# A change to a kernel

A Trainium2 kernel in Tile. Each change is traced through the code before it is run; then its result is given, and at the end why.

## The inputs

From the reference program:

~~~python
D_MODEL = 2048
BATCH = 1
SEQ = 512
DEPTH = 1
RG_WIDTH = D_MODEL // 2
RG_BLOCKS = 16
RG_BLOCK_DIM = RG_WIDTH // RG_BLOCKS
RG_CONV = 4
RG_C = 8.0
ATTN_HEADS = 8
ATTN_HEAD_DIM = 64
ATTN_V_DIM = 2 * ATTN_HEAD_DIM
ATTN_QK_WIDTH = ATTN_HEADS * 2 * ATTN_HEAD_DIM
ATTN_WIDTH = ATTN_HEADS * ATTN_V_DIM
MIX_WIDTH = RG_WIDTH + ATTN_WIDTH
IN_WIDTH = 2 * RG_WIDTH + 2 * ATTN_QK_WIDTH + ATTN_WIDTH
IN_SPLITS = (RG_WIDTH, 2 * RG_WIDTH, 2 * RG_WIDTH + ATTN_QK_WIDTH, 2 * RG_WIDTH + 2 * ATTN_QK_WIDTH)
D_FF = 5632
FFN_CONV = 3
Q_BLOCK = 128
DEEPNORM_ALPHA = (2.0 * DEPTH) ** 0.25
DEEPNORM_BETA = (8.0 * DEPTH) ** -0.25
LN_EPS = 1e-5
RMS_EPS = 1e-5
kernel_name = "hymba_rglru_diffattn_alibi_convffn_deepnorm"
_drawn_inputs = setup_inputs
def setup_inputs(seed: int = 0) -> dict:
    key = jax.random.key(seed)
    ks = jax.random.split(key, 24)
    f32 = jnp.float32
    nrm = lambda k, shape, s: jax.random.normal(k, shape, f32) * s
    a0 = jax.random.uniform(ks[9], (DEPTH, RG_WIDTH), f32, minval=0.9, maxval=0.999)
    return {
        "x": jax.random.normal(ks[0], (BATCH, SEQ, D_MODEL), f32),
        "w_in": nrm(ks[1], (DEPTH, D_MODEL, IN_WIDTH), D_MODEL ** -0.5),
        "rg_conv_w": nrm(ks[2], (DEPTH, RG_CONV, RG_WIDTH), RG_CONV ** -0.5),
        "rg_conv_b": nrm(ks[3], (DEPTH, RG_WIDTH), 0.01),
        "rg_gate_a_w": nrm(ks[4], (DEPTH, RG_BLOCKS, RG_BLOCK_DIM, RG_BLOCK_DIM), RG_BLOCK_DIM ** -0.5),
        "rg_gate_a_b": nrm(ks[5], (DEPTH, RG_WIDTH), 0.01),
        "rg_gate_x_w": nrm(ks[6], (DEPTH, RG_BLOCKS, RG_BLOCK_DIM, RG_BLOCK_DIM), RG_BLOCK_DIM ** -0.5),
        "rg_gate_x_b": nrm(ks[7], (DEPTH, RG_WIDTH), 0.01),
        "rg_lambda": jnp.log(a0) - jnp.log1p(-a0),
        "lam_q1": nrm(ks[10], (DEPTH, ATTN_HEAD_DIM), 0.1),
        "lam_k1": nrm(ks[11], (DEPTH, ATTN_HEAD_DIM), 0.1),
        "lam_q2": nrm(ks[12], (DEPTH, ATTN_HEAD_DIM), 0.1),
        "lam_k2": nrm(ks[13], (DEPTH, ATTN_HEAD_DIM), 0.1),
        "subln_g": 1.0 + nrm(ks[14], (DEPTH, ATTN_V_DIM), 0.02),
        "w_out": nrm(ks[15], (DEPTH, MIX_WIDTH, D_MODEL), MIX_WIDTH ** -0.5 * DEEPNORM_BETA),
        "ln_mix_g": 1.0 + nrm(ks[16], (DEPTH, D_MODEL), 0.02),
        "ln_mix_b": nrm(ks[17], (DEPTH, D_MODEL), 0.02),
        "w_up": nrm(ks[18], (DEPTH, D_MODEL, 2 * D_FF), D_MODEL ** -0.5),
        "ffn_conv_w": nrm(ks[19], (DEPTH, FFN_CONV, 2 * D_FF), FFN_CONV ** -0.5),
        "ffn_conv_b": nrm(ks[20], (DEPTH, 2 * D_FF), 0.01),
        "w_down": nrm(ks[21], (DEPTH, D_FF, D_MODEL), D_FF ** -0.5 * DEEPNORM_BETA),
        "ln_ffn_g": 1.0 + nrm(ks[22], (DEPTH, D_MODEL), 0.02),
        "ln_ffn_b": nrm(ks[23], (DEPTH, D_MODEL), 0.02),
    }
def setup_inputs(seed=0):
    import zlib
    import numpy as np
    out = dict(_drawn_inputs(seed))
    spreads = {}
    factors = {'rg_conv_b': 23.838,
     'rg_gate_a_b': 200.0,
     'rg_gate_x_b': 187.259,
     'lam_q1': 8.0,
     'subln_g': 8.0,
     'ln_mix_g': 2.768,
     'ln_mix_b': 2.697,
     'ffn_conv_b': 8.0,
     'ln_ffn_g': 22.619,
     'ln_ffn_b': 23.016,
     'rg_gate_a_w': 3.454}
    for name, (base, spread) in spreads.items():
        noise = np.random.default_rng([zlib.crc32(name.encode()), seed]).standard_normal(out[name].shape)
        drawn = base * np.exp(spread * noise) if base else spread * noise
        out[name] = __import__('jax').numpy.asarray(drawn.astype(out[name].dtype))
    for name, factor in factors.items():
        out[name] = (out[name] * factor).astype(out[name].dtype)
    return out
~~~

## The kernel

This version passes the check below.

~~~python
import math
from contextlib import ExitStack
import concourse.bass as bass
import concourse.tile as tile
from concourse import mybir
from concourse._compat import with_exitstack
from concourse.bass_utils import run_bass_kernel_spmd as _run
from concourse.masks import make_identity
F32 = mybir.dt.float32
F32R = mybir.dt.float32r
AF = mybir.ActivationFunctionType
ALU = mybir.AluOpType
PSUM = bass.MemoryType.PSUM
P = 128
S = 512
D = 2048
KT = D // P
RG = 1024
RGT = RG // P
H = 8
DH = 64
QB = S // P
DFF = 5632
FT = DFF // P
CHUNKS = [20, 20, 4]
ALPHA = 2.0 ** 0.25
LN_EPS = 1e-5
RMS_EPS = 1e-5
LAM_INIT = 0.8 - 0.6 * math.exp(-0.3 * 0)
NEG = -3.4028234663852886e38
C_CONVW = 0
C_CONVB = C_CONVW + RGT * 4
C_BA = C_CONVB + RGT
C_BX = C_BA + RGT
C_LAM = C_BX + RGT
C_SUB = C_LAM + RGT
C_G1 = C_SUB + 1
C_B1 = C_G1 + KT
C_G2 = C_B1 + KT
C_B2 = C_G2 + KT
C_FW = C_B2 + KT
C_FB = C_FW + 2 * FT * 3
C_LQ = C_FB + 2 * FT
NC_ = C_LQ + 4 * DH
A_BUFS = 60
T_BUFS = 12
RAW_BUFS = 3
RAW_UP = 5
W_BUFS = 3
TK = 0.65
LAG = 5.0
WARM = 7
HALF = S // 2
AHEAD = 5
PLAN = [
    ("v", 0), ("qk", 0), ("x", 0), ("x", 1), ("rec", 0), ("qk", 1), ("g", 0), ("g", 1),
    ("qk", 2), ("x", 2), ("x", 3), ("rec", 1), ("qk", 3), ("g", 2), ("g", 3),
    ("v", 1), ("qk", 4), ("x", 4), ("x", 5), ("rec", 2), ("qk", 5), ("x", 6), ("x", 7),
    ("rec", 3), ("qk", 6), ("qk", 7), ("g", 4), ("g", 5), ("g", 6), ("g", 7),
]
PLAIN = 4
PRODUCTS = ["p1", "p5", "p6", "p2", "p7", "p3", "p4"]
POOL_DT = [2, 5, 8, 11, 14]
DVE_DT = [3, 7, 11, 15]
ORDER = [8, 9, 10, 11, 12, 13, 0, 1, 2, 3, 4, 5, 14, 15, 6, 7]
def f32(ap):
    return ap.bitcast(F32)
@with_exitstack
def trunk_kernel(ctx, tc, xT, w_qkg, w_v, gate_w, w_out0, w_out, w_up0, w_up, w_down, consts, out):
    nc = tc.nc
    const = ctx.enter_context(tc.tile_pool(name="const", bufs=1))
    wp = ctx.enter_context(tc.tile_pool(name="wp", bufs=1))
    act = ctx.enter_context(tc.tile_pool(name="act", bufs=1))
    tmp = ctx.enter_context(tc.tile_pool(name="tmp", bufs=1))
    early = ctx.enter_context(ExitStack())
    rawp = early.enter_context(tc.tile_pool(name="rawp", bufs=1))
    att = early.enter_context(tc.tile_pool(name="att", bufs=1))
    dram = ctx.enter_context(tc.tile_pool(name="dram", bufs=1, space=bass.MemoryType.DRAM))
    psum = ctx.enter_context(tc.tile_pool(name="psum", bufs=1, space=PSUM))
    def bank():
        return psum.tile([P, S], F32, tag="ps", bufs=8, name="ps")
    def a_tile(dt=F32R, name="a"):
        return act.tile([P, S], dt, tag="a", bufs=A_BUFS, name=name)
    def t_tile(dt=F32, name="t"):
        return tmp.tile([P, S], dt, tag="t", bufs=T_BUFS, name=name)
    def small(n, name="sm"):
        return tmp.tile([P, n], F32, tag="sm", bufs=16, name=name, padded_shape=[P, 8])
    def split(src, hi=None, lo=None, mk=a_tile):
        hi = mk(F32R, "hi") if hi is None else hi
        lo = mk(F32R, "lo") if lo is None else lo
        nc.scalar.activation(hi, src, AF.Copy)
        nc.vector.tensor_tensor(lo, src, f32(hi), ALU.subtract)
        return hi, lo
    def mm3(ps, w, x, first, last, onto=False):
        for n, (a, b) in enumerate(((w[0], x[0]), (w[0], x[1]), (w[1], x[0]))):
            nc.tensor.matmul(
                ps, a, b, start=first and n == 0, stop=last and n == 2, skip_group_check=onto
            )
    def mm2(ps, w, x, first, last, onto=False):
        n = ps.shape[-1] // 2
        steps = [(ps, w[0], x), (ps[:, :n], w[1], x[:, :n])]
        for k, (o, a, b) in enumerate(reversed(steps) if last else steps):
            nc.tensor.matmul(
                o, a, b, start=first and k == 0, stop=last and k == 1, skip_group_check=onto
            )
    clock = [0.0]
    side = []
    def spawn(gen, delay):
        side.append([clock[0] + delay, gen])
    def tick(us):
        clock[0] += us
        for task in list(side):
            while task[0] <= clock[0]:
                try:
                    task[0] = clock[0] + next(task[1])
                except StopIteration:
                    side.remove(task)
                    break
    class Weights:
        def __init__(self):
            self.srcs, self.raws, self.parts = [], [], []
            self.pool, self.bufs, self.hold = rawp, RAW_BUFS, False
        def push(self, srcs, keep=False):
            self.srcs.extend((src, keep) for src in srcs)
        def push_tile(self, w, keep=False):
            self.push([w[:, n * 1024 : (n + 1) * 1024] for n in range(2)], keep)
        def raw(self):
            return self.pool.tile([P, 1024], F32, tag="raw", bufs=self.bufs, name="raw")
        def pair(self):
            return [
                wp.tile([P, 1024], F32R, tag=f"w{z}", bufs=W_BUFS, name=f"w{z}") for z in ("hi", "lo")
            ]
        def load(self, upto=RAW_BUFS):
            while self.srcs and len(self.raws) < upto and not self.hold:
                raw = self.raw()
                src, keep = self.srcs.pop(0)
                n = src.shape[-1]
                nc.sync.dma_start(raw[:, :n], src)
                self.raws.append((raw, n, keep))
        def split(self):
            raw, n, keep = self.raws.pop(0)
            halves = []
            if not keep:
                pair = self.pair()
            for i in range(n // 512):
                c = slice(i * 512, (i + 1) * 512)
                to = [None, None] if keep else [z[:, c] for z in pair]
                halves.append(split(raw[:, c], *to))
            self.parts.append(halves)
        def take(self):
            self.load()
            while self.raws and len(self.parts) < 2:
                self.split()
                self.load()
            return self.parts.pop(0)
    W = Weights()
    cst = const.tile([P, NC_], F32, name="cst")
    def col(i, n=1):
        return cst[:, i : i + n]
    ident = const.tile([P, P], F32, name="ident")
    ones = const.tile([P, P], F32, name="ones")
    ones_r = const.tile([P, P], F32R, name="ones_r")
    eps_ln = const.tile([P, 1], F32, name="eps_ln")
    eps_rms = const.tile([P, 1], F32, name="eps_rms")
    ndist = const.tile([P, S + P], F32, name="ndist")
    nlam = const.tile([P, 1], F32, name="nlam")
    subg = const.tile([P, 1], F32, name="subg")
    c8 = const.tile([P, RGT], F32, name="c8")
    nc8 = const.tile([P, RGT], F32, name="nc8")
    def constants():
        make_identity(nc, ident)
        nc.vector.memset(ones, 1.0)
        nc.vector.tensor_copy(ones_r, ones)
        nc.vector.memset(eps_ln, LN_EPS)
        nc.vector.memset(eps_rms, RMS_EPS)
        ndi = t_tile(mybir.dt.int32, "ndi")
        nc.gpsimd.iota(ndi, pattern=[[1, S]], base=-(S - P), channel_multiplier=-1)
        nc.gpsimd.tensor_copy(ndist[:, :S], ndi)
        nc.gpsimd.memset(ndist[:, S:], NEG)
        nc.gpsimd.affine_select(
            out=ndist[:, S - P : S],
            in_=ndist[:, S - P : S],
            compare_op=ALU.is_ge,
            fill=NEG,
            base=0,
            pattern=[[-1, P]],
            channel_multiplier=1,
        )
        lam_p = small(2, "lam_p")
        lprod = t_tile(F32, "lprod")
        for i in range(2):
            o = C_LQ + 2 * i * DH
            nc.vector.tensor_tensor(
                lprod[:, i * DH : (i + 1) * DH], col(o, DH), col(o + DH, DH), ALU.mult
            )
            nc.vector.reduce_sum(
                lam_p[:, i : i + 1], lprod[:, i * DH : (i + 1) * DH], axis=mybir.AxisListType.X
            )
        lam_e = small(2, "lam_e")
        nc.scalar.activation(lam_e, lam_p, AF.Exp)
        nc.vector.tensor_tensor(nlam, lam_e[:, 1:2], lam_e[:, 0:1], ALU.subtract)
        nc.vector.tensor_scalar_add(nlam, nlam, -LAM_INIT)
        nc.vector.tensor_scalar_mul(subg, col(C_SUB), 1.0 - LAM_INIT)
        lam = col(C_LAM, RGT)
        labs = small(RGT, "labs")
        nc.scalar.activation(labs, lam, AF.Abs)
        u = small(RGT, "u")
        nc.scalar.activation(u, labs, AF.Exp, scale=-1.0)
        den = small(RGT, "den")
        nc.vector.tensor_scalar_add(den, u, 2.0)
        nc.vector.reciprocal(den, den)
        s_ = small(RGT, "s")
        nc.vector.tensor_tensor(s_, u, den, ALU.mult)
        s2 = small(RGT, "s2")
        nc.vector.tensor_tensor(s2, s_, s_, ALU.mult)
        poly = small(RGT, "poly")
        nc.vector.memset(poly, 1.0 / 19.0)
        for k in range(17, 0, -2):
            nc.vector.tensor_tensor(poly, poly, s2, ALU.mult)
            nc.vector.tensor_scalar_add(poly, poly, 1.0 / k)
        nc.vector.tensor_tensor(poly, poly, s_, ALU.mult)
        lmin = small(RGT, "lmin")
        nc.vector.tensor_scalar(lmin, lam, 0.0, 8.0, ALU.min, ALU.mult)
        nc.vector.scalar_tensor_tensor(c8, poly, -16.0, lmin, ALU.mult, ALU.add)
        nc.vector.tensor_scalar_mul(nc8, c8, -1.0)
    mix = [None] * KT
    x = [None] * KT
    warm = t_tile(F32R, "warm")
    nc.vector.memset(f32(warm), 0.0)
    wps = bank()
    for _ in range(WARM):
        nc.tensor.matmul(wps, warm[:, :P], warm, start=True, stop=True)
    vt = [None] * QB
    def load_x(kt):
        if kt < KT:
            x[kt] = t_tile(F32, "xraw")
            nc.sync.dma_start(x[kt], xT[kt])
    def v_proj(n):
        pv = [bank() for _ in range(QB)]
        if n == 0:
            load_x(0)
            W.load(1)
            load_x(1)
            W.load(2)
            load_x(2)
            load_x(3)
            W.load(3)
        for unit in range(KT // 2):
            if n == 0:
                x[2 * unit] = split(x[2 * unit])
            parts = W.take()
            if n + unit == 0:
                parts += W.take()
            if n == 0:
                x[2 * unit + 1] = split(x[2 * unit + 1])
                load_x(2 * unit + 4)
                load_x(2 * unit + 5)
            for i in range(2):
                kt = 2 * unit + i
                for tt in range(QB):
                    xs = [z[:, tt * P : (tt + 1) * P] for z in x[kt]]
                    mm3(pv[tt], xs, parts[i], kt == 0, kt == KT - 1)
                tick(4 * TK)
            if n == 0 and unit == 0:
                nc.sync.dma_start(cst, consts)
            if n == 0 and unit == 4:
                constants()
        for tt in range(QB):
            vt[tt] = split(pv[tt])
    def proj():
        ps = bank()
        for half in range(2):
            parts = W.take()
            for kk in range(8):
                kt = half * 8 + kk
                hi, lo = parts[kk // 4]
                c = slice((kk % 4) * P, (kk % 4 + 1) * P)
                mm3(ps, (hi[:, c], lo[:, c]), x[kt], kt == 0, kt == KT - 1)
                if kt < KT - 1:
                    tick(TK)
        return ps
    def attention(h, q, k, v):
        bias = att.tile([P, S + P], F32, tag="bias", bufs=1, name="bias")
        nc.gpsimd.tensor_scalar(
            bias, ndist, float(2.0 ** (-8.0 * (h + 1) / H)), 0.0, ALU.mult, ALU.add
        )
        def scores(qb):
            L = max((qb + 1) * P, 256)
            off = (QB - 1 - qb) * P
            mx = small(2, "mx")
            sc = []
            for c in range(2):
                ps = bank()
                qs = q[c][:, qb * P : (qb + 1) * P]
                nc.tensor.matmul(ps[:, :L], qs, k[c][:, :L], start=True, stop=False)
                nc.tensor.matmul(ps[:, :L], qs, k[2 + c][:, :L], start=False, stop=True)
                s = t_tile(F32, "s")
                nc.vector.tensor_tensor_reduce(
                    s[:, :L], ps[:, :L], bias[:, off : off + L], scale=1.0, scalar=NEG,
                    op0=ALU.add, op1=ALU.max, accum_out=mx[:, c : c + 1],
                )
                sc.append(s)
            nmx = small(2, "nmx")
            nc.vector.tensor_scalar_mul(nmx, mx, -1.0)
            den = small(2, "den")
            for c in range(2):
                nc.scalar.activation(
                    sc[c][:, :L], sc[c][:, :L], AF.Exp, bias=nmx[:, c : c + 1],
                    accum_out=den[:, c : c + 1],
                )
            rec = small(2, "rec")
            nc.vector.reciprocal(rec, den)
            nc.vector.tensor_tensor(rec[:, 1:2], rec[:, 1:2], nlam, ALU.mult)
            L = (qb + 1) * P
            nc.vector.tensor_scalar_mul(sc[0][:, :L], sc[0][:, :L], rec[:, 0:1])
            nc.vector.scalar_tensor_tensor(
                sc[0][:, :L], sc[1][:, :L], rec[:, 1:2], sc[0][:, :L], ALU.mult, ALU.add
            )
            return sc[0]
        def turn(qb, w, wt):
            pt = bank()
            for kb in range(qb + 1):
                nc.tensor.transpose(
                    pt[:, kb * P : (kb + 1) * P], w[:, kb * P : (kb + 1) * P], ident
                )
            src = pt[:, : (qb + 1) * P].rearrange("p (b q) -> p b q", q=P)
            dst = slice((qb % 2) * P, (qb % 2 + 1) * P)
            hi, lo = (z[:, : qb + 1, dst] for z in wt)
            nc.scalar.activation(hi, src, AF.Copy)
            nc.vector.tensor_tensor(lo, src, f32(hi), ALU.subtract)
        def pair(pr):
            n = 2 * (pr + 1)
            return [
                att.tile([P, n, 2 * P], F32R, tag=f"wt{pr}", bufs=2, name="wt") for _ in range(2)
            ]
        def values(po, pr, wt):
            n = 2 * (pr + 1)
            for kb in range(n):
                vs = [z[:, (h % 4) * P : (h % 4 + 1) * P] for z in v[kb]]
                mm3(
                    po[:, pr * 2 * P : (pr + 1) * 2 * P], vs, [z[:, kb, :] for z in wt],
                    kb == 0, kb == n - 1,
                )
        po = None
        prev = scores(0)
        yield LAG
        for pr in range(2):
            wt = pair(pr)
            for z in wt:
                nc.gpsimd.memset(f32(z[:, 2 * pr + 1, :P]), 0.0)
            cur = scores(2 * pr + 1)
            turn(2 * pr, prev, wt)
            yield LAG
            if pr == 0:
                prev = scores(2)
            turn(2 * pr + 1, cur, wt)
            yield LAG
            if pr == 0:
                po = bank()
            values(po, pr, wt)
        sq = t_tile(F32, "sq")
        nc.scalar.activation(sq, po, AF.Square)
        sqs = split(sq, mk=t_tile)
        yield 4.0
        pss = bank()
        for i in range(2):
            nc.tensor.matmul(pss, ones_r, sqs[i], start=i == 0, stop=i == 1)
        rs = t_tile(F32, "rs")
        nc.scalar.activation(rs, pss, AF.Sqrt, scale=1.0 / P, bias=eps_rms)
        nc.vector.reciprocal(rs, rs)
        o = a_tile(F32, "mix")
        nc.vector.scalar_tensor_tensor(o, po, subg, rs, ALU.mult, ALU.mult)
        mix[RGT + h] = o
    def rg_in(j):
        ps = proj()
        uu = t_tile(F32, "uu")
        nc.scalar.activation(
            uu, ps, AF.Identity, scale=col(C_CONVW + 4 * j + 3), bias=col(C_CONVB + j)
        )
        for t in range(1, 4):
            nc.vector.scalar_tensor_tensor(
                uu[:, t:], ps[:, : S - t], col(C_CONVW + 4 * j + 3 - t), uu[:, t:],
                ALU.mult, ALU.add,
            )
        return uu, split(uu, mk=t_tile)
    def recurrence(j0, us, w):
        hi, lo = w
        gates = []
        for i, (uu, s) in enumerate(us):
            for g in range(2):
                c = slice((2 * i + g) * P, (2 * i + g + 1) * P)
                pg = bank()
                mm3(pg, (hi[:, c], lo[:, c]), s, True, True)
                gt = t_tile(F32, "gt")
                nc.scalar.activation(gt, pg, AF.Sigmoid, bias=col((C_BA, C_BX)[g] + j0 + i))
                gates.append(gt)
        ms, as_ = [], []
        for i in range(2):
            j, r = j0 + i, gates[2 * i]
            a = t_tile(F32, "a")
            nc.scalar.activation(a, r, AF.Exp, scale=c8[:, j : j + 1])
            nc.scalar.activation(r, r, AF.Tanh, scale=nc8[:, j : j + 1])
            as_.append(a)
        for i in range(2):
            uu, ig, r, a = us[i][0], gates[2 * i + 1], gates[2 * i], as_[i]
            nc.gpsimd.tensor_tensor(ig, ig, uu, ALU.mult)
            m = t_tile(F32, "m")
            nc.vector.tensor_tensor(m, a, a, ALU.mult)
            nc.vector.scalar_tensor_tensor(m, m, 1.0, r, ALU.add, ALU.mult)
            ms.append(m)
        for m in ms:
            nc.scalar.activation(m, m, AF.Sqrt)
        for i in range(2):
            nc.vector.tensor_tensor(ms[i], ms[i], gates[2 * i + 1], ALU.mult)
            hh = a_tile(F32, "hh")
            nc.vector.tensor_tensor_scan(hh, as_[i], ms[i], 0.0, ALU.mult, ALU.add)
            mix[j0 + i] = hh
        yield 0.0
    def rg_gate(j):
        ps = proj()
        g = t_tile(F32, "gg")
        nc.scalar.activation(g, ps, AF.Gelu_apprx_tanh)
        nc.vector.tensor_tensor(mix[j], mix[j], g, ALU.mult)
    def qk_of(h):
        comp = [slice(0, DH), slice(DH, P)]
        ps = proj()
        q = [a_tile(F32R, "q") for _ in range(2)]
        for c in range(2):
            own, other = comp[c], comp[1 - c]
            nc.scalar.activation(q[c][own], ps[own], AF.Copy, scale=DH**-0.5)
            nc.vector.scalar_tensor_tensor(
                q[c][other], ps[own], DH**-0.5, f32(q[c][own]), ALU.mult, ALU.subtract
            )
        ps = proj()
        k = [a_tile(F32R, "k") for _ in range(4)]
        for c in range(2):
            nc.gpsimd.memset(f32(k[2 + c][comp[1 - c]]), 0.0)
        for c in range(2):
            own, other = comp[c], comp[1 - c]
            split(ps[own], k[c][own], k[2 + c][own])
            nc.scalar.activation(k[c][other], ps[own], AF.Copy)
        spawn(attention(h, q, k, list(vt)), 6.5)
    for kind, i in PLAN:
        if kind == "v":
            if i == 0:
                W.push([w_v[0, 0, :, :512], w_v[0, 0, :, 512:]])
            W.push([w_v[i, u] for u in range(1 - i, KT // 2)])
        elif kind == "rec":
            W.push([gate_w[i]], keep=True)
        else:
            t = {"qk": 2 * i, "x": 2 * H + i, "g": 2 * H + RGT + i}[kind]
            for n in range(2 if kind == "qk" else 1):
                W.push_tile(w_qkg[t + n])
    W.push([w_out0[u] for u in range(KT // 4)])
    for dt in range(KT - 2):
        W.push_tile(w_out[dt], keep=dt == KT - 4)
    W.push([w_up0[u] for u in range(KT // 2)], keep=True)
    for i in range(2, PLAIN):
        for g in range(2):
            W.push_tile(w_up[2 * (i - 2) + g])
    ms = [None] * KT
    def split_mix():
        for i, f in enumerate(ORDER):
            while mix[f] is None:
                yield TK
            ms[i] = split(mix[f])
            yield 2 * TK
    us = {}
    for kind, i in PLAN:
        if kind == "v":
            v_proj(i)
        elif kind == "qk":
            qk_of(i)
        elif kind == "x":
            us[i] = rg_in(i)
        elif kind == "rec":
            spawn(recurrence(2 * i, [us.pop(2 * i), us.pop(2 * i + 1)], W.take()[0]), 4.0)
        else:
            if i == RGT - 2:
                spawn(split_mix(), 0.0)
            rg_gate(i)
        tick(TK)
    class Norm:
        def __init__(self):
            self.zs, self.qs = t_tile(F32, "zs"), t_tile(F32, "qs")
            self.m, self.r = t_tile(F32, "mean"), t_tile(F32, "rstd")
            self.ps = {}
        def shift(self, y):
            pc = bank()
            nc.tensor.matmul(pc, ones, y, start=True, stop=True)
            self.c = t_tile(F32, "shift")
            nc.scalar.activation(self.c, pc, AF.Copy, scale=1.0 / P)
        def add(self, j, y, tok=slice(0, S), eng=nc.gpsimd):
            zs, qs = self.zs[:, tok], self.qs[:, tok]
            if j == 0:
                nc.scalar.activation(qs, y, AF.Square)
                eng.tensor_copy(zs, y)
            else:
                sq = t_tile(F32, "sq")[:, tok]
                nc.scalar.activation(sq, y, AF.Square)
                (nc.vector if j == KT - 2 else eng).tensor_tensor(zs, zs, y, ALU.add)
                eng = nc.vector if j == KT - 2 else nc.gpsimd
                eng.tensor_tensor(qs, qs, sq, ALU.add)
        def sums(self, z, q, tok, first):
            if first:
                self.ps[tok.start] = bank()
            for i, t in enumerate((z, q)):
                nc.tensor.matmul(
                    self.ps[tok.start][:, i * HALF : (i + 1) * HALF], ones, t,
                    start=first and i == 0, stop=not first and i == 1,
                )
        def presum(self, tok):
            self.sums(self.zs[:, tok], self.qs[:, tok], tok, True)
        def last(self, y, tok):
            sq = t_tile(F32, "sq")[:, tok]
            nc.scalar.activation(sq, y, AF.Square)
            self.sums(y, sq, tok, False)
            ps = self.ps.pop(tok.start)
            m, r = self.m[:, tok], self.r[:, tok]
            nc.scalar.activation(r, ps[:, :HALF], AF.Square, scale=1.0 / D)
            nc.vector.tensor_scalar_mul(m, ps[:, :HALF], 1.0 / D)
            nc.vector.scalar_tensor_tensor(r, ps[:, HALF:], 1.0 / D, r, ALU.mult, ALU.subtract)
            nc.scalar.activation(r, r, AF.Sqrt, bias=eps_ln)
            nc.vector.reciprocal(r, r)
        def apply(self, y, tok, sub=nc.vector, mul=nc.vector):
            sub.tensor_tensor(y, y, self.m[:, tok], ALU.subtract)
            mul.tensor_tensor(y, y, self.r[:, tok], ALU.mult)
    halves = [slice(0, HALF), slice(HALF, S)]
    norm = Norm()
    ys, xrs, wl = [], [], []
    def residual(dt, ps):
        y = a_tile(F32, "y")
        nc.vector.scalar_tensor_tensor(y, xrs.pop(0), ALPHA, ps, ALU.mult, ALU.add)
        if dt == 0:
            norm.shift(y)
        nc.vector.tensor_tensor(y, y, norm.c, ALU.subtract)
        ys.append(y)
        norm.add(dt, y)
    for dt in range(KT):
        if dt == 3:
            W.hold = True
        if W.hold and not W.raws:
            assert not side
            early.close()
            W.pool = ctx.enter_context(tc.tile_pool(name="rawu", bufs=1))
            W.bufs, W.hold = RAW_UP, False
            W.load()
        xr = t_tile(F32, "xr")
        nc.sync.dma_start(xr, xT[dt])
        xrs.append(xr)
        if dt == 0:
            continue
        if dt == 1:
            pair = [bank(), bank()]
            for u in range(KT // 4):
                parts = W.take()
                for kk in range(4):
                    i = 4 * u + kk
                    tick(2 * TK)
                    assert ms[i] is not None
                    hi, lo = parts[kk // 2]
                    for o in range(2):
                        c = slice((kk % 2 * 2 + o) * P, (kk % 2 * 2 + o + 1) * P)
                        mm3(pair[o], (hi[:, c], lo[:, c]), ms[i], i == 0, i == KT - 1)
            for o in range(2):
                residual(o, pair[o])
            continue
        if dt >= KT - 2:
            wl.append([W.take(), W.take()])
            ys.append(a_tile(F32, "y"))
            continue
        ps = bank()
        for n in range(2):
            parts = W.take()
            for kk in range(8):
                i = n * 8 + kk
                hi, lo = parts[kk // 4]
                c = slice((kk % 4) * P, (kk % 4 + 1) * P)
                mm3(ps, (hi[:, c], lo[:, c]), ms[i], i == 0, i == KT - 1)
        residual(dt, ps)
    for tok in halves:
        for dt in range(KT - 2, KT):
            ps = bank()
            for i in range(KT):
                hi, lo = wl[dt - KT + 2][i // 8][i % 8 // 4]
                c = slice((i % 4) * P, (i % 4 + 1) * P)
                mm3(ps[:, tok], (hi[:, c], lo[:, c]), [z[:, tok] for z in ms[i]], i == 0, i == KT - 1)
                if dt == KT - 1 and i == 11:
                    norm.presum(tok)
            y = ys[dt][:, tok]
            nc.vector.scalar_tensor_tensor(
                y, xrs[dt - KT + 2][:, tok], ALPHA, ps[:, tok], ALU.mult, ALU.add
            )
            nc.vector.tensor_tensor(y, y, norm.c[:, tok], ALU.subtract)
            if dt < KT - 1:
                norm.add(dt, y, tok)
            else:
                norm.last(y, tok)
    x1 = [[None, None] for _ in range(KT)]
    x1d = dram.tile([KT, P, S], F32, name="x1d")
    hidd = dram.tile([FT, P, S], F32, name="hidd")
    ks = [k for j in range(KT // 2) for k in (j, j + KT // 2)]
    pu = [bank() for _ in range(4)]
    wu = [None] * KT
    def sides(z):
        return z[:, :HALF], z[:, HALF:]
    def up_first(n, tok):
        kt, h = ks[n], int(tok.start > 0)
        if wu[n] is None:
            wu[n : n + 2] = W.take()
        x1[kt][h] = a_tile(F32R, "x1")
        y = ys[kt][:, tok]
        norm.apply(y, tok, nc.gpsimd if h and n > 1 else nc.vector)
        nc.scalar.activation(y, y, AF.Identity, scale=col(C_G1 + kt), bias=col(C_B1 + kt))
        xs = split(y, *sides(x1[kt][h]))
        hi, lo = wu[n]
        for t in range(4):
            c = slice(t * P, (t + 1) * P)
            mm3(pu[t][:, tok], (hi[:, c], lo[:, c]), xs, n + h == 0, n == KT - 1 and h == 1)
        if h and n % 2:
            for k in (ks[n - 1], kt):
                nc.sync.dma_start(x1d[k], ys[k])
    for n in range(KT + AHEAD):
        if n < KT:
            up_first(n, halves[0])
        if n >= AHEAD:
            up_first(n - AHEAD, halves[1])
    form = {}
    def forms(j):
        a, b = ys[j], ys[j + KT // 2]
        sub = nc.gpsimd.tensor_tensor
        t14, t23 = t_tile(F32, "t14"), t_tile(F32, "t23")
        (t1, t4), (t2, t3) = sides(t14), sides(t23)
        (b11, b12), (b21, b22) = sides(a), sides(b)
        sub(t1, b12, b11, ALU.subtract)
        sub(t2, t1, b22, ALU.subtract)
        sub(t4, t2, b21, ALU.add)
        sub(t3, b22, b12, ALU.subtract)
        form["p1", j], form["p2", j] = x1[j][0], x1[j + KT // 2][0]
        form["p3", j] = x1[j + KT // 2][1]
        for name, t in (("p5", t1), ("p4", t4)):
            z = form[name, j] = a_tile(F32R, "hl")
            hi, lo = sides(z)
            nc.scalar.activation(hi, t, AF.Copy, scale=-1.0)
            nc.vector.scalar_tensor_tensor(lo, t, -1.0, f32(hi), ALU.mult, ALU.subtract)
        for name, t in (("p6", t2), ("p7", t3)):
            form[name, j] = a_tile(F32R, "hl")
            split(t, *sides(form[name, j]))
    def conv(t, src, ti, *ds):
        for d in ds:
            nc.vector.scalar_tensor_tensor(
                t[:, d:], src[:, : S - d], col(C_FW + 3 * ti + 2 - d), t[:, d:], ALU.mult, ALU.add
            )
    def tap(src, ti):
        t = t_tile(F32, "cv")
        nc.scalar.activation(t, src, AF.Identity, scale=col(C_FW + 3 * ti + 2), bias=col(C_FB + ti))
        return t
    def activate(i, pss):
        g, u = [tap(ps, 2 * i + n) for n, ps in enumerate(pss)]
        conv(g, pss[0], 2 * i, 1, 2)
        conv(u, pss[1], 2 * i + 1, 1, 2)
        nc.scalar.activation(g, g, AF.Gelu_apprx_tanh)
        nc.vector.tensor_tensor(g, g, u, ALU.mult)
        nc.sync.dma_start(hidd[i], g)
    class Pair:
        def __init__(self, i):
            self.i, self.raw, self.w = i, {}, {}
        def load(self, *names):
            for name in names:
                g, n = {"r21": (1, 0), "r22": (1, 1), "r11": (0, 0), "r12": (0, 1)}[name]
                raw = self.raw[name] = W.raw()
                nc.sync.dma_start(raw, w_up[2 * (self.i - 2) + g][:, n * 1024 : (n + 1) * 1024])
        def onto(self, name, src):
            g, n = src
            nc.gpsimd.dma_start(
                self.raw[name], w_up[2 * (self.i - 2) + g][:, n * 1024 : (n + 1) * 1024],
                accum_op=ALU.add,
            )
        def split(self, name, raw):
            self.w[name] = split(self.raw[raw], *W.pair())
        def before(self, at):
            add = nc.vector.tensor_tensor
            if at == -6:
                self.load("r21")
                self.onto("r21", (1, 1))
            elif at == -4:
                self.load("r11", "r12")
            elif at == -2:
                self.split("p1", "r11")
                s2 = self.raw["s2"] = W.raw()
                add(s2, self.raw["r21"], self.raw["r11"], ALU.add)
                self.onto("r11", (1, 0))
            elif at == -1:
                self.split("p5", "r21")
            elif at == 0:
                self.load("r22")
                self.split("p6", "s2")
            elif at == 1:
                self.split("p2", "r12")
            elif at == 2:
                add(self.raw["s2"], self.raw["s2"], self.raw["r12"], ALU.add)
                self.split("p7", "r11")
            elif at == 3:
                self.split("p3", "s2")
            elif at == 4:
                self.split("p4", "r22")
        def product(self, at):
            if at == 0:
                self.x, self.y, self.z = bank(), bank(), bank()
            name = PRODUCTS[at]
            ps = {"p5": self.y, "p3": self.y, "p2": self.z}.get(name, self.x)
            new = name in ("p1", "p5", "p2")
            hi, lo = self.w.pop(name)
            n = KT // 2
            for j in range(n):
                c = slice(j * P, (j + 1) * P)
                mm2(ps, (hi[:, c], lo[:, c]), form[name, j], new and j == 0, j == n - 1, not new)
        def early(self, at):
            two = lambda z: z.rearrange("p (z t) -> p z t", z=2)
            copy, add = nc.scalar.activation, nc.vector.tensor_tensor
            a, b = slice(0, HALF), slice(HALF, S)
            x, y, z = [two(k) for k in (self.x, self.y, self.z)]
            if at == 1:
                self.cg = W.pool.tile([P, 2 * S], F32, tag="c", bufs=3, name="cg")
                self.g2 = two(self.cg)
                copy(self.g2[:, :, a], x, AF.Copy)
            elif at == 2:
                self.p5 = two(t_tile(F32, "p5"))
                copy(self.p5, y, AF.Copy)
            elif at == 3:
                copy(self.g2[:, :, b], x, AF.Copy)
            elif at == 4:
                add(self.g2[:, :, a], self.g2[:, :, a], z, ALU.add)
            elif at == 5:
                self.cu = W.pool.tile([P, 2 * S], F32, tag="c", bufs=3, name="cu")
                self.u2 = two(self.cu)
                copy(self.u2[:, :, b], x, AF.Copy, scale=-1.0)
            elif at == 6:
                add(self.g2[:, :, b], self.g2[:, :, b], y, ALU.add)
                nc.gpsimd.dma_start(self.cg[:, :S], self.cg[:, S:], accum_op=ALU.add)
                add(self.u2[:, :, b], self.u2[:, :, b], self.p5, ALU.subtract)
            elif at == 7:
                copy(self.u2[:, :, a], x, AF.Copy, scale=-1.0)
                nc.gpsimd.dma_start(self.cu[:, :S], self.cu[:, S:], accum_op=ALU.add)
        def late(self, at):
            if at == 8:
                self.g = tap(self.cg[:, :S], 2 * self.i)
            elif at == 9:
                conv(self.g, self.cg, 2 * self.i, 1)
            elif at == 10:
                conv(self.g, self.cg, 2 * self.i, 2)
                self.u = tap(self.cu[:, :S], 2 * self.i + 1)
            elif at == 11:
                conv(self.u, self.cu, 2 * self.i + 1, 1)
                nc.scalar.activation(self.g, self.g, AF.Gelu_apprx_tanh)
            elif at == 13:
                conv(self.u, self.cu, 2 * self.i + 1, 2)
            elif at == 14:
                nc.vector.tensor_tensor(self.g, self.g, self.u, ALU.mult)
            elif at == 15:
                nc.sync.dma_start(hidd[self.i], self.g)
    pairs = [Pair(i) for i in range(PLAIN, FT)]
    NP = len(PRODUCTS)
    def step(k, what, *reach):
        for n, pair in enumerate(pairs):
            if k - NP * n in range(*reach):
                getattr(pair, what)(k - NP * n)
    activate(0, pu[:2])
    activate(1, pu[2:])
    j = 0
    for i in range(2, PLAIN):
        pss = []
        for g in range(2):
            ps = bank()
            for half in range(2):
                parts = W.take()
                left = 4 * (PLAIN - i) - 2 * g - half
                if left <= 6:
                    step(-left, "before", -6, 5)
                for kk in range(8):
                    kt = half * 8 + kk
                    hi, lo = parts[kk // 4]
                    c = slice((kk % 4) * P, (kk % 4 + 1) * P)
                    for h, tok in enumerate(halves):
                        mm3(
                            ps[:, tok], (hi[:, c], lo[:, c]), sides(x1[kt][h]),
                            kt + h == 0, kt == KT - 1 and h == 1,
                        )
                forms(j)
                j += 1
            pss.append(ps)
        activate(i, pss)
    W.push([w_down[n] for n in range(sum(CHUNKS[:-1]) * 2)])
    W.push([w_down[n] for n in range(sum(CHUNKS[:-1]) * 2, FT * 2)], keep=True)
    hid = {}
    def ready(upto):
        for i in range(len(hid), min(upto, FT)):
            t = t_tile(F32, "hid")
            nc.sync.dma_start(t, hidd[i])
            hid[i] = split(t)
    last = NP * len(pairs)
    for k in range(last):
        step(k, "early", 1, 8)
        step(k, "before", -6, 5)
        step(k, "late", 8, 16)
        step(k, "product", 0, NP)
        ready({last - 5: 4, last - 3: 12, last - 2: 16}.get(k, 0))
        if k == last - 4:
            W.load()
    for k in range(last, last + 9):
        step(k, "early", 1, 8)
        step(k, "late", 8, 16)
    def down_blocks():
        while True:
            for hi, lo in W.take():
                for n in range(4):
                    c = slice(n * P, (n + 1) * P)
                    yield hi[:, c], lo[:, c]
    acc, wd = [], down_blocks()
    norm2 = Norm()
    at = 0
    for c, n in enumerate(CHUNKS[:-1]):
        ready(at + n)
        for dt in range(KT):
            if c == 0:
                acc.append(a_tile(F32, "acc"))
                nc.sync.dma_start(acc[dt], x1d[dt])
            ps = bank()
            for kk in range(n):
                mm3(ps, next(wd), hid[at + kk], kk == 0, kk == n - 1)
                if dt == KT - 1 and kk:
                    ready(at + n + kk)
            nc.vector.scalar_tensor_tensor(
                acc[dt], acc[dt], 1.0 if c else ALPHA, ps, ALU.mult, ALU.add
            )
            if c == len(CHUNKS) - 2:
                if dt == 3:
                    norm2.shift(acc[0])
                for d in range(4) if dt == 3 else [dt] if dt > 3 else []:
                    nc.gpsimd.tensor_tensor(acc[d], acc[d], norm2.c, ALU.subtract)
        at += n
    CH = CHUNKS[-1]
    ready(FT)
    hs = [hid[FT - CH + k] for k in range(CH)]
    def finish(tok, dp):
        o = t_tile(F32, "o")
        for i in range(2):
            dt = 2 * dp + i
            y = acc[dt][:, tok]
            norm2.apply(y, tok, *[nc.gpsimd if dt in POOL_DT else nc.vector] * 2)
            oi, g, b = o[:, i * HALF : (i + 1) * HALF], col(C_G2 + dt), col(C_B2 + dt)
            if dt in DVE_DT:
                nc.vector.tensor_scalar(oi, y, g, b, ALU.mult, ALU.add)
            else:
                nc.scalar.activation(oi, y, AF.Identity, scale=g, bias=b)
        nc.sync.dma_start(out[:, 2 * dp : 2 * dp + 2, tok], o.rearrange("p (i t) -> p i t", i=2))
    wd = []
    for tok in halves:
        for dt in range(KT):
            if len(wd) <= dt:
                wd.extend(W.take())
            hi, lo = wd[dt]
            ps = bank()[:, tok]
            for kk in range(CH):
                cc = slice(kk * P, (kk + 1) * P)
                mm3(ps, (hi[:, cc], lo[:, cc]), [z[:, tok] for z in hs[kk]], kk == 0, kk == CH - 1)
            if dt == KT - 1:
                norm2.presum(tok)
            y = acc[dt][:, tok]
            nc.vector.tensor_tensor(y, y, ps, ALU.add)
            if dt < KT - 1:
                norm2.add(dt, y, tok, nc.vector)
            else:
                norm2.last(y, tok)
            if tok.start and dt % 2:
                finish(halves[0], dt // 2)
    for dp in range(KT // 2):
        finish(halves[1], dp)
_INS = ["xT", "w_qkg", "w_v", "gate_w", "w_out0", "w_out", "w_up0", "w_up", "w_down", "consts"]
def _layout(inputs):
    import numpy as np
    g = {k: np.asarray(v) for k, v in inputs.items()}
    f = np.float32
    def tiles(w, cols):
        k = w.shape[0] // P
        w = w.reshape(k, P, -1, P)
        return np.ascontiguousarray(w.transpose(2, 1, 0, 3)[cols]).reshape(len(cols), P, k * P)
    a = {}
    a["xT"] = np.ascontiguousarray(g["x"][0].T).reshape(KT, P, S)
    w = g["w_in"][0]
    rgx, rgg = list(range(0, 8)), list(range(8, 16))
    qk = [t for h in range(H) for t in (16 + h, 24 + h)]
    a["w_qkg"] = tiles(w, qk + rgx + rgg)
    wv = w[:, 4096:].reshape(KT // 2, 2, P, 2, 512)
    a["w_v"] = np.ascontiguousarray(wv.transpose(3, 0, 2, 1, 4)).reshape(2, KT // 2, P, 1024)
    gw = np.zeros((RGT // 2, P, 2, 2, P), f)
    for i, n in enumerate(("rg_gate_a_w", "rg_gate_x_w")):
        b = g[n][0].reshape(RGT // 2, 2, 2, 64, 64)
        gw[:, :64, :, i, :64] = b[:, :, 0].transpose(0, 2, 1, 3)
        gw[:, 64:, :, i, 64:] = b[:, :, 1].transpose(0, 2, 1, 3)
    a["gate_w"] = gw.reshape(RGT // 2, P, 4 * P)
    wo = g["w_out"][0].reshape(KT, P, D)[ORDER].reshape(D, D)
    a["w_out"] = tiles(wo, list(range(2, KT)))
    w = wo.reshape(KT // 4, 4, P, KT, P)[:, :, :, :2]
    a["w_out0"] = np.ascontiguousarray(w.transpose(0, 2, 1, 3, 4)).reshape(KT // 4, P, 1024)
    up = [t for i in range(FT) for t in (i, FT + i)]
    a["w_up"] = tiles(g["w_up"][0], up[4:])
    w = g["w_up"][0].reshape(2, KT // 2, P, 2 * FT, P)[:, :, :, up[:4]]
    a["w_up0"] = np.ascontiguousarray(w.transpose(1, 2, 0, 3, 4)).reshape(KT // 2, P, 1024)
    wd = g["w_down"][0].reshape(FT, P, KT, P)
    parts, at = [], 0
    for n in CHUNKS:
        w = wd[at : at + n].transpose(1, 2, 0, 3).reshape(P, -1, 1024)
        parts.append(w.transpose(1, 0, 2))
        at += n
    a["w_down"] = np.ascontiguousarray(np.concatenate(parts))
    c = np.zeros((P, NC_), f)
    def put(at, v):
        c[:, at : at + v.shape[1]] = v
    put(C_CONVW, g["rg_conv_w"][0].reshape(4, RGT, P).transpose(2, 1, 0).reshape(P, -1))
    for at, n in ((C_CONVB, "rg_conv_b"), (C_BA, "rg_gate_a_b"), (C_BX, "rg_gate_x_b"),
                  (C_LAM, "rg_lambda"), (C_SUB, "subln_g"), (C_G1, "ln_mix_g"),
                  (C_B1, "ln_mix_b"), (C_G2, "ln_ffn_g"), (C_B2, "ln_ffn_b")):
        put(at, g[n][0].reshape(-1, P).T)
    fw = g["ffn_conv_w"][0].reshape(3, 2 * FT, P)[:, up]
    put(C_FW, fw.transpose(2, 1, 0).reshape(P, -1))
    put(C_FB, g["ffn_conv_b"][0].reshape(2 * FT, P)[up].T)
    for i, n in enumerate(("lam_q1", "lam_k1", "lam_q2", "lam_k2")):
        put(C_LQ + i * DH, np.broadcast_to(g[n][0], (P, DH)))
    a["consts"] = c
    return a
def build(arrays):
    import concourse.bacc as bacc
    nc = bacc.Bacc("TRN2", target_bir_lowering=False, num_devices=1)
    args = [
        nc.dram_tensor(f"in_{n}", arrays[n].shape, F32, kind="ExternalInput").ap() for n in _INS
    ]
    args.append(nc.dram_tensor("out", (P, KT, S), F32, kind="ExternalOutput").ap())
    with tile.TileContext(nc) as tc:
        trunk_kernel(tc, *args)
    return nc
def kernel(**inputs):
    import numpy as np
    arrays = _layout(inputs)
    nc = build(arrays)
    r = _run(nc, [{f"in_{n}": arrays[n] for n in _INS}], core_ids=[0])
    got = r.results[0]["out"]
    return np.ascontiguousarray(got.transpose(1, 0, 2).reshape(D, S).T)[None]
~~~

## The check

Each version is built for the chip and then run in the instruction-level simulator with its race detector on. The run must end, and the outputs must be finite and agree with the reference within bounds. A version can fail by a data race, a semaphore race, a deadlock, NaN or inf, wrong values, a read of memory that it has not written, or a refusal by the build. The simulator fills memory that was never written with NaN and refuses most reads of bytes that still belong to an earlier tile. Tile gives a tile its slot at its first write; tiles of one tag take their slots in the order in which the code first writes them, while other ready work may be reordered; a deadlock over slots is found when the kernel is built. The race detector takes semaphore waits and drains, with what follows from them, as order. Queue order serves between TensorE's matmuls and transposes, except in the row-tile case below; on another engine it does not order a compute instruction's write after an earlier compute instruction's read, whatever the distance. It also counts as data races, when nothing orders them, two engines on one PSUM bank and 32-partition quadrant, reads included; two matmuls from different row tiles of one tiling mode into one bank and quadrant; and two Pool instructions in which different Q7 cores both read or both write the same 16 partitions, the cores being counted from each operand's start partition. A wait on an engine's compute instruction covers its earlier compute instructions. Most reads of SBUF or PSUM bytes last written under another tensor's name are refused, padding included.

## Change 1, to the kernel above

~~~diff
--- before.py
+++ after.py
@@ -42,10 +42,10 @@
 C_FB = C_FW + 2 * FT * 3
 C_LQ = C_FB + 2 * FT
 NC_ = C_LQ + 4 * DH
-A_BUFS = 60
+A_BUFS = 56
 T_BUFS = 12
 RAW_BUFS = 3
-RAW_UP = 5
+RAW_UP = 6
 W_BUFS = 3
 TK = 0.65
 LAG = 5.0
@@ -266,7 +266,8 @@
             if n == 0 and unit == 4:
                 constants()
         for tt in range(QB):
-            vt[tt] = split(pv[tt])
+            vl = att.tile([P, S], F32R, tag="vl", bufs=6, name="vl")
+            vt[tt] = split(pv[tt], lo=vl)
     def proj():
         ps = bank()
         for half in range(2):
@@ -567,7 +568,9 @@
             continue
         if dt >= KT - 2:
             wl.append([W.take(), W.take()])
-            ys.append(a_tile(F32, "y"))
+            if dt == KT - 2:
+                last2 = W.pool.tile([P, 2 * S], F32, tag="c", bufs=4, name="y")
+            ys.append(last2[:, :S] if dt == KT - 2 else last2[:, S:])
             continue
         ps = bank()
         for n in range(2):
@@ -721,7 +724,7 @@
             a, b = slice(0, HALF), slice(HALF, S)
             x, y, z = [two(k) for k in (self.x, self.y, self.z)]
             if at == 1:
-                self.cg = W.pool.tile([P, 2 * S], F32, tag="c", bufs=3, name="cg")
+                self.cg = W.pool.tile([P, 2 * S], F32, tag="c", bufs=4, name="cg")
                 self.g2 = two(self.cg)
                 copy(self.g2[:, :, a], x, AF.Copy)
             elif at == 2:
@@ -732,7 +735,7 @@
             elif at == 4:
                 add(self.g2[:, :, a], self.g2[:, :, a], z, ALU.add)
             elif at == 5:
-                self.cu = W.pool.tile([P, 2 * S], F32, tag="c", bufs=3, name="cu")
+                self.cu = W.pool.tile([P, 2 * S], F32, tag="c", bufs=4, name="cu")
                 self.u2 = two(self.cu)
                 copy(self.u2[:, :, b], x, AF.Copy, scale=-1.0)
             elif at == 6:
@@ -743,21 +746,22 @@
                 copy(self.u2[:, :, a], x, AF.Copy, scale=-1.0)
                 nc.gpsimd.dma_start(self.cu[:, :S], self.cu[:, S:], accum_op=ALU.add)
         def late(self, at):
-            if at == 8:
+            if at == 10:
                 self.g = tap(self.cg[:, :S], 2 * self.i)
-            elif at == 9:
                 conv(self.g, self.cg, 2 * self.i, 1)
-            elif at == 10:
+            elif at == 11:
                 conv(self.g, self.cg, 2 * self.i, 2)
-                self.u = tap(self.cu[:, :S], 2 * self.i + 1)
-            elif at == 11:
-                conv(self.u, self.cu, 2 * self.i + 1, 1)
+            elif at == 12:
                 nc.scalar.activation(self.g, self.g, AF.Gelu_apprx_tanh)
             elif at == 13:
+                self.u = tap(self.cu[:, :S], 2 * self.i + 1)
+            elif at == 14:
+                conv(self.u, self.cu, 2 * self.i + 1, 1)
+            elif at == 15:
                 conv(self.u, self.cu, 2 * self.i + 1, 2)
-            elif at == 14:
+            elif at == 17:
                 nc.vector.tensor_tensor(self.g, self.g, self.u, ALU.mult)
-            elif at == 15:
+            elif at == 18:
                 nc.sync.dma_start(hidd[self.i], self.g)
     pairs = [Pair(i) for i in range(PLAIN, FT)]
     NP = len(PRODUCTS)
@@ -802,14 +806,14 @@
     for k in range(last):
         step(k, "early", 1, 8)
         step(k, "before", -6, 5)
-        step(k, "late", 8, 16)
+        step(k, "late", 10, 19)
         step(k, "product", 0, NP)
         ready({last - 5: 4, last - 3: 12, last - 2: 16}.get(k, 0))
         if k == last - 4:
             W.load()
-    for k in range(last, last + 9):
+    for k in range(last, last + 12):
         step(k, "early", 1, 8)
-        step(k, "late", 8, 16)
+        step(k, "late", 10, 19)
     def down_blocks():
         while True:
             for hi, lo in W.take():
~~~

### Trace

**Step 1. The hunks.**
- `A_BUFS` 60→56: tag "a" loses 4 slots of 2 KiB. `RAW_UP` 5→6: tag "raw" in the later pool gains 4 KiB.
- `v_proj`: the low part of each `vt[tt]` moves to `att`, tag "vl", 6 slots of 2 KiB.
- At `dt == KT - 2` one `[P, 2 * S]` tile of tag "c" is made; `ys[14]` and `ys[15]` are its halves.
- Tag "c" goes from 3 to 4 bufs (4 KiB each) in both calls.
- `late` moves from offsets 8..15 to 10..18, with reach `10, 19`; the tail loop goes from `last + 9` to `last + 12`.

**Step 2. Space.** Tags "a", "w", "t" and "sm" and the constants live throughout. They come to about 7264 + 24576 + 114688 + 24576 + 512 = 171616 bytes.
- Later pools: raw 6×4096 = 24576 and c 4×4096 = 16384, total 212576. The old version had 8192 more in "a" and 20480 + 12288, which is also 212576.
- Early pools: raw 12288, bias 2560, wt 12288, vl 12288, total 211040.

224 − 16 KiB is 212992. The late total is the old one to the byte, and the early total lies below it. Space closes.

**Step 3. Does "vl" with 6 slots hold 8 tiles?** `v_proj(0)` takes 4. `v_proj(1)` takes 2 free slots and needs two back. Those are read by `values` of heads 0..3, through `list(vt)` captured at each spawn. On the model clock `qk 3` spawns at 185.9, so its last `values` comes at 185.9 + 6.5 + 25 = 217.4. `v_proj(1)` runs from 207.35 to 248.95 and splits only at its end, so every old reader stands earlier in the code. `split(pv[tt], lo=vl)` writes the whole tile before any read. The tiles sit in `early`, which closes after `assert not side`.

**Step 4. Tag "a" while attention runs.** x takes 32, vt 4 (before, 8). At the k tiles of `qk 7` (clock 372): 14 mix tiles, 6 of head 6, 6 of head 7, total 62 against 56; before, 66 against 60. The excess is 6 both times. Head 6's `scores` release its six tiles and take only banks, "t" tiles and "sm" tiles, so they can go ahead of the blocked writer.

While `split_mix` runs, just before head 7's last `values`, the count is 32 + 4 + 16 + 7 = 59. That `values` needs no "a" tile and frees 4. From 404.3 on, `g 7` frees two x tiles per matmul group and each split adds a net one. Head 7's own `o` comes at 408, when about 12 x tiles are free: 59 − 12 = 47. This closes.

**Step 5. The output projection.** ms takes 32, ys 14 (two are now in "c"), the kept column 14 takes 8: 54. The second `W.take()` at `dt == 15` splits `w_up0[0]` ahead, 4 tiles: 58 against 56 (before, 60 against 60). Can the blocked split hang? What frees slots is the `for tok in halves` loop, which writes banks, "t" tiles and `last2`, none in "a". In its second half the column-14 weights are released. The split is only late.

**Step 6. `up_first`.** At n = 12: 14 ys, 13 first-half x1, 7 second-half, weights for positions 7..15 (18): 52, then 53. At n = 15: 14 + 16 + 10 + 12 = 52. After the loop: 46. This fits.

**Step 7. `forms`, the tightest place.** Each j adds 4 "hl" tiles and frees two ys, or one in "a" for j = 6 and 7. Before `forms(5)`: 20 + 4 + 32 = 56, full. Its four `sub` calls release `ys[5]` and `ys[13]`, giving 54; p5 and p4 fit, p6 and p7 wait.

Who frees next? The matmuls of `i = 3, g = 1, half = 0` read `x1[0..7][1]` for the last time, freeing 8. They need a bank and weights from "whi"/"wlo", nothing from "a", and the waiting `t23` blocks no "t" tile they need. Afterwards the count is 24 + 2 + 24 = 50. `forms(6)` gives 53, and `forms(7)` gives 52 + 4 = 56 exactly: 32 hl plus 24 x1, that is 7 products × 8. No cycle.

**Step 8. The end of the "a" tag.**
- At `last - 5` the last pair has done p1, p5 and p6: 24 are free and 8 are wanted. At `last - 3`, 40 free, 24 wanted in all; at `last - 2`, 48 and 32.
- Chunk 0: 40 hid + 16 acc = 56. At `dt == KT - 1`, `ready(at + n + kk)` takes a pair only after the matmul of `kk` has let go of more.
- Chunk 1: the take that splits a kept weight ahead falls at dt 15, kk 12, with 56 − 24 + 8 + 4 = 44.
- Last chunk: 16 acc + 8 hs + 32 kept = 56.

All fit.

**Step 9. Tag "c" and the new `ys`.** `W.pool` is the later pool by dt 14: the hold begins at dt 3, and three raws are used up within two more columns. `last2` is first written by `scalar_tensor_tensor` on `ys[14][:, tok]`, each half before its readers. Its last readers are the x1d stores, `forms(6)` and `forms(7)`, before any `cg`. Slicing a slice is what `hi[:, c]` already does.

For pair n, `cg` is made at 7n+1 and last read at 7n+11; `cu` at 7n+5 and 7n+15. With 4 slots `cg` of n+2 wants its slot at 7n+15 and `cu` of n+2 at 7n+19, both after release. `early` writes all four quarters of `cg` and `cu` before the accumulating DMA reads them.

**Step 10. `late`.** Order per pair: tap g and conv 1 at 10, conv 2 at 11, Gelu at 12, tap u at 13, convs at 14 and 15, product at 17, store at 18. Same arithmetic, and after the accumulates issued at 6 and 7, which Tile orders by the overlapping bytes. `g` lives 10..18 and `u` 13..17, so two `g`, one `u` and one `p5` use about 4 of 12 "t" slots. For n = 39, 273 + 18 = 291 = `last + 11`, the tail's last trip. All stores to `hidd` thus precede `ready(20)`, and the `ready` calls inside the loop reach only rows 0..15, stored long before.

**Step 11. Weighing.** No race, value or space fault was found. The riskiest new point is the slot supply in `forms(5)`, closed by `sides(x1[kt][h])` in the next half's matmuls, which free eight slots without wanting one. Next is the `w_up0` split held back in step 5. The forecast is a pass, with a slot deadlock as the remaining risk.

Verdict before the run: it passes the check (chance of passing: 86 in 100).

### Result

The version passed the check. It also gave the right result on a Trainium2 chip.

## Why change 1 passed

A near version deadlocked:

~~~text
DeadlockException: Deadlock detected!
Tile hi_5696 (needed by I-5698, InstActivation from kernel.py::91) is waiting for a slot of tag 'a' of pool 'act' (bufs=56); all of that tag's slots are held by hi_4353, hi_4404, hi_4417, hi_4445, hi_4458, hi_4474, hi_4514, hi_4527, hi_4556, hi_4569, hi_4582, hi_4610, hi_4620, hi_4630, hi_4640, hi_4658, hi_5620, hi_5624, hi_5663, hi_5667, hi_5692, lo_4354, lo_4405, lo_4418, lo_4446, lo_4459, lo_4475, lo_4515, lo_4528, lo_4557, lo_4570, lo_4583, lo_4611, lo_4621, lo_4631, lo_4641, lo_4659, lo_5621, lo_5625, lo_5664, lo_5668, lo_5693, y_4750, y_4759, y_4833, y_4903, y_4967, y_5060, y_5134, y_520 [cut]
[cut]
~~~

From that version to this one:

~~~diff
--- before.py
+++ after.py
@@ -569,5 +569,7 @@
         if dt >= KT - 2:
             wl.append([W.take(), W.take()])
-            ys.append(a_tile(F32, "y"))
+            if dt == KT - 2:
+                last2 = W.pool.tile([P, 2 * S], F32, tag="c", bufs=4, name="y")
+            ys.append(last2[:, :S] if dt == KT - 2 else last2[:, S:])
             continue
         ps = bank()
~~~

The place that decides is the start of the last two output columns. `keep=dt == KT - 4` puts column 14's weights in tag "a", and the second `W.take()` at `dt == 15` splits `w_up0[0]` ahead. That makes 32 `ms` tiles, 8 kept weights, 14 `y` tiles and 4 for the split: 58 wanted of 56.

The near version's message fits. Its uncut part shows 21 `hi` and 21 `lo` holders: 16 pairs of `ms`, likely four of column 14, likely one of `w_up0[0]`. With 14 `y` tiles (the list is cut) that fills 56, and `hi_5696` waits.

There `ys[14]` was also an "a" tile, first written after `hi_5696`. By the check's rule, tiles of one tag are first written in code order, so it waits too. `norm.presum(tok)` needs that `y` through `norm.add`. Its bank is first written before the second half's `ps = bank()`, so those matmuls wait. They are the last readers of column 14's weights, whose release `hi_5696` needs: a cycle. The message prints only the full tag; the rest of the chain is read from the code.

`last2 = W.pool.tile([P, 2 * S], F32, tag="c", bufs=4, name="y")` takes `ys[14]` and `ys[15]` out of that order. The split is still late, but the `halves` loop writes nothing in "a" and runs on to free the weights.

The trace in hindsight. The forecast was right. Step 5 decided it: it found 58 against 56 and closed it with the `for tok in halves` loop writing "banks, "t" tiles and `last2`, none in "a"". The near version failed at exactly that point.

Step 11 put `forms(5)` ahead of the held-back `w_up0` split as the riskiest point; the near version's message points to the split. The clock times in steps 3 and 4 add up the yields alone; `tick` resumes a task only at a tick, so the code's model gives times a little later (head 3's last `values` near 220), which changes no conclusion.

The pass settles the open doubt about a slot deadlock at `forms(5)`, where the count is 56, and at the 62 wanted in `qk 7`. The chip run gave the right result, so the outcome does not rest on the simulator alone.

To carry over. When a change shrinks a tag's slots and a prefetched split may block on it, list every later first write in that tag, and check that the work which frees the slots needs none of them, not even through the order of PSUM banks.
